# A change to a kernel

A Trainium2 kernel in Tile for eight cores. Each change is traced through the code before it is run; then its result is given, and at the end why.

## The inputs

From the reference program:

~~~python
D_MODEL = 2048
BATCH = 1
SEQ = 256
DEPTH = 1
EPS = 1e-6
N_BRANCHES = 3
DSA_HEADS = 16
DSA_HEAD_DIM = 128
DSA_KV_RANK = 512
DSA_SCALE = DSA_HEAD_DIM ** -0.5
IDX_HEADS = 16
IDX_HEAD_DIM = 128
IDX_SCALE = IDX_HEAD_DIM ** -0.5
IDX_W_SCALE = IDX_HEADS ** -0.5
DSA_TOPK_MAX = 256
Q_BLOCK = 128
SSD_EXPAND = 2
SSD_INNER = SSD_EXPAND * D_MODEL
SSD_HEAD_DIM = 64
SSD_HEADS = SSD_INNER // SSD_HEAD_DIM
SSD_GROUPS = 8
SSD_STATE = 128
SSD_CONV = 4
SSD_CHUNK = 128
MEM_LEN = 256
MEM_HEADS = 4
MEM_HEAD_DIM = 512
FFN_DIM = 5632
FFN_CONV = 3
DSA_Q_COLS = DSA_HEADS * DSA_HEAD_DIM
IDX_Q_COLS = IDX_HEADS * IDX_HEAD_DIM
SSD_BC_COLS = SSD_GROUPS * SSD_STATE
SSD_XBC_COLS = SSD_INNER + 2 * SSD_BC_COLS
MEM_COLS = MEM_HEADS * MEM_HEAD_DIM
GATE_COLS = N_BRANCHES * D_MODEL
IN_SPLITS = (DSA_Q_COLS, DSA_KV_RANK, IDX_Q_COLS, IDX_HEAD_DIM, IDX_HEADS,
             SSD_INNER, SSD_XBC_COLS, SSD_HEADS, MEM_COLS, GATE_COLS)
IN_COLS = sum(IN_SPLITS)
~~~

The reference program's inputs, by name, type and shape, before any split over the cores:

~~~text
x: bfloat16 [1, 256, 2048]
mem: bfloat16 [1, 256, 2048]
pre_mix_g: bfloat16 [1, 2048]
w_in: bfloat16 [1, 2048, 23248]
kv_norm_g: bfloat16 [1, 512]
w_uk: bfloat16 [1, 16, 128, 512]
w_uv: bfloat16 [1, 16, 512, 128]
ssd_conv_w: bfloat16 [1, 4, 6144]
ssd_conv_b: bfloat16 [1, 6144]
dt_bias: bfloat16 [1, 64]
a_log: bfloat16 [1, 64]
d_skip: bfloat16 [1, 64]
ssd_norm_g: bfloat16 [1, 4096]
mem_norm_g: bfloat16 [1, 2048]
w_mem_k: bfloat16 [1, 2048, 2048]
w_mem_v: bfloat16 [1, 2048, 2048]
w_br_a: bfloat16 [1, 2048, 2048]
w_br_b: bfloat16 [1, 4096, 2048]
w_br_c: bfloat16 [1, 2048, 2048]
w_out: bfloat16 [1, 2048, 2048]
post_mix_g: bfloat16 [1, 2048]
pre_ffn_g: bfloat16 [1, 2048]
w_up: bfloat16 [1, 2048, 11264]
ffn_conv_w: bfloat16 [1, 3, 11264]
ffn_conv_b: bfloat16 [1, 11264]
w_down: bfloat16 [1, 5632, 2048]
post_ffn_g: bfloat16 [1, 2048]
~~~

## The kernel

This version passes the check below. Parts that the changes do not touch are left out, as marked.

~~~python
from concourse import mybir
import concourse.bass as bass
ALL8 = ("core_a", "core_b", "hbm")
G = [list(range(8))]
F32 = mybir.dt.float32
BF = mybir.dt.bfloat16
AF = mybir.ActivationFunctionType
OP = mybir.AluOpType
AX = mybir.AxisListType
NEG = -1.0e30
TAKEN = -3.0e38
EPS = 1e-6
# ... lines 13 to 38 left out
def kernel(tc, ins, outs):
    nc = tc.nc
    V, S, P, T = nc.vector, nc.scalar, nc.gpsimd, nc.tensor
    ds = bass.ds
    with (
        tc.sbuf_pool(name="cst", bufs=1) as cst,
        tc.sbuf_pool(name="m1p", bufs=12) as m1p,
        tc.sbuf_pool(name="m2p", bufs=8) as m2p,
        tc.sbuf_pool(name="w4p", bufs=2) as w4p,
        tc.sbuf_pool(name="wts", bufs=8) as wts,
        tc.sbuf_pool(name="big", bufs=6) as big,
        tc.sbuf_pool(name="wrk", bufs=2) as wrk,
# ... lines 51 to 53 left out
    ):
        S.preload_act_table_set("exp_and_others")
        def b8(name, shape, dt=BF):
            return big.tile(shape, dt, name=name, tag="b8", padded_shape=None)
        def mm_ps(name, shape, dt=F32):
            return pmm.tile(shape, dt, name=name, tag="mm")
# ... lines 60 to 62 left out
            return pat.tile(shape, dt, name=name, tag="at")
# ... lines 64 to 68 left out
        def kview(ap):
            return ap.rearrange("(t p) n -> p t n", p=128)
        V0 = cst.tile([16, 128], BF, name="V0")
        nc.sync.dma_start(out=V0[:], in_=ins["pre_mix_g"][0, :].rearrange("(j p) -> j p", p=128))
        x_sb = b8("x_sb", [128, 2, 2048])
        for hf in range(2):
            for tb in range(2):
                nc.sync.dma_start(out=x_sb[:, tb, hf * 1024:(hf + 1) * 1024], in_=ins["x"][0, tb * 128:(tb + 1) * 128, hf * 1024:(hf + 1) * 1024])
        spid = nc.sync.partition_id()
        V1 = cst.tile([24, 128], BF, name="V1")
        S.dma_start(out=V1[0:16, :], in_=ins["mem_norm_g"][0, :].rearrange("(j p) -> j p", p=128))
        S.dma_start(out=V1[16:20, :], in_=ins["kv_norm_g"][0, :].rearrange("(j p) -> j p", p=128))
        S.dma_start(out=V1[20:24, :], in_=ins["ssd_norm_g"][0, :].rearrange("(j p) -> j p", p=128))
# ... lines 82 to 89 left out
        trib = cst.tile([128, 128], BF, name="trib")
        V.tensor_copy(trib[:], tri[:])
        cau = cst.tile([128, 128], F32, name="cau")
        P.memset(cau[:], 0.0)
        P.affine_select(out=cau[:], in_=cau[:], pattern=[[-1, 128]], compare_op=OP.is_ge, fill=NEG, base=0, channel_multiplier=1)
# ... lines 95 to 100 stand in the diff
        P.dma_start(out=VB[16:24, :], in_=cw[0, :, 4096:6144].rearrange("k (a c) -> k a c", a=2)[:, :, ds(gpid * 128, 128)])
        P.dma_start(out=VB[24:28, :], in_=cb_[0, ds(gpid * 512, 512)].rearrange("(j p) -> j p", p=128))
        P.dma_start(out=VB[28:30, :], in_=cb_[0, 4096:6144].rearrange("(a c) -> a c", a=2)[:, ds(gpid * 128, 128)])
        vb = cst.tile([128, 24], BF, name="vb")
        P.dma_start(out=vb[:, 0:8], in_=ins["dt_bias"][0, :].partition_broadcast(128))
        P.dma_start(out=vb[:, 8:16], in_=ins["a_log"][0, :].partition_broadcast(128))
        P.dma_start(out=vb[:, 16:24], in_=ins["d_skip"][0, :].partition_broadcast(128))
        def wtile(name, parts, eng=None, pin=False):
            t = wts.tile([128, 16, 256], BF, name=name, tag="w")
            o = 0
            for src, n in parts:
                d = (eng or nc.sync).dma_start(out=t[:, :, o:o + n], in_=kview(src))
# ... lines 113 to 116 left out
        def win(base, mul, off, n):
            return w_in[0, :, ds(spid * mul + (base + off), n)]
        w_xs = [wts.tile([128, 16, 256], BF, name=f"w_xs{i}", tag="w") for i in range(2)]
        for i in range(2):
            for hf in range(2):
                nc.sync.dma_start(out=w_xs[i][:, hf * 8:(hf + 1) * 8, :], in_=kview(w_in[0, hf * 1024:(hf + 1) * 1024, ds(spid * 512 + (C_XS + i * 256), 256)]))
        wsm = w4p.tile([128, 16, 90], BF, name="wsm", tag="w4")
        nc.sync.dma_start(out=wsm[:, :, 26:90], in_=kview(win(C_KV, 64, 0, 64)))
        nc.sync.dma_start(out=wsm[:, :, 0:16], in_=kview(win(C_KI, 16, 0, 16)))
        nc.sync.dma_start(out=wsm[:, :, 16:18], in_=kview(win(C_WI, 2, 0, 2)))
        nc.sync.dma_start(out=wsm[:, :, 18:26], in_=kview(win(C_DT, 8, 0, 8)))
        w_qi = wts.tile([128, 16, 256], BF, name="w_qi", tag="w")
        for hf in range(2):
            nc.sync.dma_start(out=w_qi[:, hf * 8:(hf + 1) * 8, :], in_=kview(w_in[0, hf * 1024:(hf + 1) * 1024, ds(spid * 256 + C_QI, 256)]))
        w_bc = wtile("w_bc", [(win(C_B, 128, 0, 128), 128), (win(C_C, 128, 0, 128), 128)])
        hT = b8("hT", [128, 16, 256])
        lT = b8("lT", [128, 16, 256])
        mem_sb = [b8(f"mem_sb{t}", [128, 2048]) for t in range(2)]
        wu = ins["w_up"]
        w_u = [{}, {}]
        def load_u(off, half, held=False):
            t = wts.tile([128, 16, 256], BF, name=f"w_u{half}_{off}", tag="w")
            if held:
# ... lines 140 to 145 stand in the diff
        w_d = {}
        def load_d(j0, j1, eng, held=False):
            t = wts.tile([128, j1 - j0, 8, 256], BF, name=f"w_d{j0}", tag="w")
            if held:
                hold(t[0:1, 0, 0, 0:2])
            for j in range(j0, j1):
                (eng.dma_start(out=t[:, j - j0], in_=wd_r[:, j * 128:(j + 1) * 128, :].rearrange("r p n -> p r n")))
                for r in range(8):
                    w_d[(r, j)] = t[:, j - j0, r, :]
# ... lines 155 to 160 left out
        for t in range(2):
            V.tensor_reduce(out=sel[:, t, t * 16:(t + 1) * 16], in_=idf[:].rearrange("p (r a) -> p a r", r=8), axis=AX.X, op=OP.add)
        epsc = cst.tile([128, 1], F32, name="epsc")
        V.memset(epsc[:], EPS)
        def rsqrt(dst, src, n, mul, name, dstb=None):
            t = wrk.tile([128, n], F32, name=name, tag="rs")
            S.activation(out=t[:], in_=src, func=AF.Ln, scale=mul, bias=epsc[:])
            if dstb is not None:
                S.activation(out=dstb, in_=t[:], func=AF.Exp, scale=-0.5)
            S.activation(out=dst, in_=t[:], func=AF.Exp, scale=-0.5)
        I32 = mybir.dt.int32
        def nrsqrt(dst, src, n, mul, name, E=V):
            a = wrk.tile([128, n], F32, name=name + "a", tag="nr", bufs=6)
            y = wrk.tile([128, n], F32, name=name + "y", tag="nr", bufs=6)
            t = wrk.tile([128, n], F32, name=name + "t", tag="nr", bufs=6)
            V.tensor_scalar(out=a[:], in0=src, scalar1=mul, scalar2=EPS, op0=OP.mult, op1=OP.add)
            V.tensor_scalar(out=y[:].bitcast(I32), in0=a[:].bitcast(I32), scalar1=1, scalar2=None, op0=OP.logical_shift_right)
            V.tensor_scalar(out=y[:].bitcast(I32), in0=y[:].bitcast(I32), scalar1=-1, scalar2=0x5F3759DF, op0=OP.mult, op1=OP.add)
            V.tensor_scalar(out=a[:], in0=a[:], scalar1=-0.5, scalar2=None, op0=OP.mult)
            for i in range(3):
                E.tensor_tensor(out=t[:], in0=y[:], in1=y[:], op=OP.mult)
                E.tensor_tensor(out=t[:], in0=t[:], in1=a[:], op=OP.mult)
                if E is P:
                    P.tensor_scalar(out=t[:], in0=t[:], scalar1=1.5, scalar2=None, op0=OP.add)
                    P.tensor_tensor(out=y[:] if i < 2 else dst, in0=t[:], in1=y[:], op=OP.mult)
                    continue
                V.scalar_tensor_tensor(out=y[:] if i < 2 else dst, in0=t[:], scalar=1.5, in1=y[:], op0=OP.add, op1=OP.mult)
        def sumsq(src, name, pin=False):
            ss = cst.tile([128, 2], F32, name=name + "ss")
            d0 = wrk.tile([128, 2048], BF, name=name + "d0", tag="dd", bufs=1)
            i0 = S.activation(out=d0[:], in_=src[0], func=AF.Square, accum_out=ss[:, 0:1])
            d1 = w4p.tile([128, 2048], BF, name=name + "d1", tag="w4")
            i1 = V.scalar_tensor_tensor(out=d1[:], in0=src[1], scalar=1.0, in1=src[1], op0=OP.mult, op1=OP.mult, accum_out=ss[:, 1:2])
# ... lines 194 to 214 left out
        ET = mybir.EngineType
        xT = cst.tile([128, 16, 256], BF, name="xT")
        x_v = [x_sb[:, 0, :], x_sb[:, 1, :]]
        with tc.manual_schedule(engines={ET.PE, ET.Activation, ET.DVE}):
# ... lines 219 to 234 left out
            for g in range(4):
# ... lines 236 to 238 left out
                S.copy(xT[:, 4 * g:4 * g + 4, :], hps[g][:])
# ... lines 240 to 243 left out
            xps = mm_ps("xbc0", [128, 2, 256])
# ... lines 245 to 249 left out
            for ci, (src, c0, c1) in enumerate(((hT, 26, 90), (hT, 0, 26), (lT, 0, 26))):
                for tb in range(2):
                    for k in range(16):
                        T.matmul(spt[:, tb, c0:c1], lhsT=src[:, k, tb * 128:(tb + 1) * 128], rhs=wsm[:, k, c0:c1], start=(ci == 0 and tb == 0 and k == 0), stop=(ci != 1 and k == 15), skip_group_check=True)
# ... lines 254 to 263 left out
        def gather(dst, src, pat_, rearr=False, sizes=None):
            with tc.collective(replica_groups=G, shared_outs=[dst], sems=1) as cc:
                (recv,) = cc.sems
                kw = {"rearrange": pat_} if rearr else {"repeat": pat_}
                inc = cc.remote_dma_broadcast_einops(dst, src, remote_sem=recv, sizes=sizes, **kw)
                cc.wait_inc(recv, inc, acquire=[dst])
        def multi(dsts):
            return tc.collective(replica_groups=G, shared_outs=[d for d in dsts], sems=len(dsts))
        def bcast(cc, i, dst, src):
            return cc.remote_dma_broadcast_einops(dst, src, remote_sem=cc.sems[i], repeat="R p f -> S p R f")
        def softmax(src, n, nh, dst, name):
            mx = wrk.tile([128, nh], F32, name=name + "mx", tag="smx")
            V.tensor_reduce(out=mx[:], in_=src, axis=AX.X, op=OP.max, negate=True)
            sm = wrk.tile([128, nh], F32, name=name + "sm", tag="ssm")
            ex = wrk.tile([128, nh, 256], F32, name=name + "ex", tag="t2", bufs=5)
            for h in range(nh):
                S.activation(out=ex[:, h, 0:n], in_=src[:, h, :], func=AF.Exp, bias=mx[:, h:h + 1], accum_out=sm[:, h:h + 1])
# ... lines 281 to 283 left out
        V2 = cst.tile([48, 128], BF, name="V2")
        P.memset(V2[:], 0.0)
        def hold(ap):
            P.memset(ap, 0.0)
        def chunk(ps, w, rhs, j):
# ... lines 289 to 300 stand in the diff
        mid = tc.manual_schedule(engines={ET.DVE, ET.Activation})
        mid.__enter__()
        xsT = m2p.tile([128, 4, 256], BF, name="xsT", tag="m2")
        bcT = m1p.tile([128, 2, 256], BF, name="bcT", tag="m1")
        qip = mm_ps("qip", [128, 2, 256])
# ... lines 306 to 310 left out
        S.activation(out=Aneg[:], in_=vb[:, 8:16], func=AF.Exp)
        kit = cst.tile([128, 2, 16], F32, name="kit")
        for tb in range(2):
            V.tensor_scalar(out=kit[:, tb, :], in0=spt[:, tb, 0:16], scalar1=rsx[:, tb:tb + 1], scalar2=None, op0=OP.mult)
        cks = m1p.tile([128, 2, 64], BF, name="cks", tag="m1")
        for tb in range(2):
# ... lines 317 to 320 left out
        with multi(kid) as cc:
            incs = [bcast(cc, tb, kid[tb], kit[:, tb, :]) for tb in range(2)]
            incs.append(bcast(cc, 2, ckG[:], cks[:].rearrange("p t c -> p (t c)")))
            for d in range(3):
                cc.wait_inc(cc.sems[d], incs[d], acquire=[kid[d]])
        w_z = [wts.tile([128, 8, 512], BF, name=f"w_z{i}", tag="w") for i in range(2)]
        hold(w_z[0][0:1, 0, 0:2])
        for i in range(2):
            nc.sync.dma_start(out=w_z[i][:], in_=kview(w_in[0, i * 1024:(i + 1) * 1024, ds(spid * 512 + C_Z, 512)]))
        for tb in range(2):
# ... lines 331 to 337 left out
        for tb in range(2):
            V.scalar_tensor_tensor(out=dtr[:, tb, :], in0=spt[:, tb, 18:26], scalar=rsx[:, tb:tb + 1], in1=vb[:, 0:8], op0=OP.mult, op1=OP.add)
        V.scalar_tensor_tensor(out=tmp16[:], in0=dtr[:], scalar=-1.0, in1=dtr[:], op0=OP.mult, op1=OP.max)
        S.activation(out=tmp16[:], in_=tmp16[:], func=AF.Exp, scale=-1.0)
        us, es, xrs = [], [], []
        for g, ps in ((0, xps), (1, xps1)):
            xr = m1p.tile([128, 2, 256], BF, name=f"xr{g}", tag="m1")
            V.tensor_tensor(out=xr[:], in0=ps[:], in1=bc(RB[:].unsqueeze(1), [128, 2, 256]), op=OP.mult)
            for j in range(2):
                ct = 2 * g + j
                u = wrk.tile([128, 256], F32, name=f"cu{ct}", tag="t1", bufs=8)
                S.activation(out=u[:], in_=xr[:, j, :], func=AF.Identity, scale=VBT[:, 12 + ct:13 + ct], bias=VBT[:, 24 + ct:25 + ct])
                us.append(u)
                xrs.append(xr)
        def tap(k, ct):
            sh = 3 - k
            V.scalar_tensor_tensor(out=us[ct][:, sh:256], in0=xrs[ct][:, ct % 2, 0:256 - sh], scalar=VBT[:, 4 * k + ct:4 * k + ct + 1], in1=us[ct][:, sh:256], op0=OP.mult, op1=OP.add)
        def act(ct):
            e = wrk.tile([128, 256], F32, name=f"ce{ct}", tag="t1", bufs=8)
# ... lines 357 to 360 left out
        V.tensor_scalar(out=tmp16[:], in0=tmp16[:], scalar1=1.0, scalar2=None, op0=OP.add)
        S.activation(out=tmp16[:], in_=tmp16[:], func=AF.Ln)
# ... lines 363 to 370 left out
        V.scalar_tensor_tensor(out=dt[:], in0=dtr[:], scalar=0.0, in1=tmp16[:], op0=OP.max, op1=OP.add)
        tap(0, 2)
        av = cst.tile([128, 2, 8], F32, name="av")
        V.scalar_tensor_tensor(out=av[:], in0=dt[:], scalar=-1.0, in1=bc(Aneg[:].unsqueeze(1), [128, 2, 8]), op0=OP.mult, op1=OP.mult)
# ... lines 375 to 378 left out
        V.tensor_tensor(out=avh[:, 1], in0=av[:], in1=avh[:, 0], op=OP.subtract)
        tap(1, 3)
        V.tensor_tensor(out=av[:], in0=avh[:, 0], in1=avh[:, 1], op=OP.add)
# ... lines 382 to 386 left out
        for tb in range(2):
            r_ = rsx[:, tb:tb + 1]
            V.tensor_scalar(out=wi[:, tb, :], in0=spt[:, tb, 16:18], scalar1=r_, scalar2=r_, op0=OP.mult, op1=OP.mult)
        V.tensor_scalar(out=wi[:], in0=wi[:], scalar1=(128 ** -0.5) * 0.25, scalar2=None, op0=OP.mult)
# ... lines 391 to 395 left out
        V.tensor_scalar(out=rsq[:, 0:2], in0=rsx[:], scalar1=512 ** -0.5, scalar2=None, op0=OP.mult)
        V.tensor_scalar(out=rsq[:, 2:4], in0=rsx[:], scalar1=128 ** -0.5, scalar2=None, op0=OP.mult)
        rhx = cst.tile([128, 2], F32, name="rhx")
        V.tensor_scalar(out=rhx[:], in0=rsx[:], scalar1=0.5, scalar2=None, op0=OP.mult)
# ... lines 400 to 430 left out
            ys = wrk.tile([128, 512], BF, name=f"ys{c}", tag="t1", bufs=8)
# ... lines 432 to 436 left out
                yb = wrk.tile([128, 512], BF, name=f"yb{c}", tag="t1", bufs=8)
# ... lines 438 to 468 left out
        for tb in range(2):
            sq = wrk.tile([128, 8, 64], BF, name=f"ksq{tb}", tag="t1", bufs=8)
# ... lines 471 to 482 left out
        for tb in range(2):
# ... lines 484 to 487 left out
        V.tensor_tensor(out=xr2[:], in0=xps2[:], in1=bc(RB[:].unsqueeze(1), [128, 2, 256]), op=OP.mult)
        cu = [wrk.tile([128, 256], F32, name=f"cu{4 + j}", tag="t1", bufs=8) for j in range(2)]
# ... lines 490 to 493 left out
        for tb in range(2):
# ... lines 495 to 498 left out
            t0 = wrk.tile([128, 256], F32, name=f"ix0{tb}", tag="t1", bufs=8)
            t1 = wrk.tile([128, 256], F32, name=f"ix1{tb}", tag="t1", bufs=8)
# ... lines 501 to 507 left out
        S.activation(out=eac[:], in_=acp[:, 1, :], func=AF.Exp)
        nacum = cst.tile([128, 2, 8], F32, name="nacum")
        V.tensor_scalar(out=nacum[:], in0=acp[:], scalar1=-1.0, scalar2=None, op0=OP.mult)
# ... lines 511 to 534 left out
        def load_g(i, held=False):
# ... lines 536 to 541 left out
        for tb in range(2):
# ... lines 543 to 548 left out
        ce = [wrk.tile([128, 256], F32, name=f"ce{4 + j}", tag="t1", bufs=8) for j in range(2)]
# ... lines 550 to 558 left out
        for tb in range(2):
            for r in range(4):
                T.transpose(ckTp[:, r, tb * 128:(tb + 1) * 128], ckn[:, tb, 2 * r:2 * r + 2, :].rearrange("p a b -> p (a b)"), idb[:])
        V.tensor_tensor(out=ckT[:], in0=ckTp[:], in1=bc(VT1[:, 32:36].unsqueeze(2), [128, 4, 256]), op=OP.mult)
# ... lines 563 to 566 left out
            yv = m1p.tile([128, 512], BF, name=f"yd{c}", tag="m1")
# ... lines 568 to 591 left out
        wk = [m1p.tile([32, 256], F32, name=f"wk{i}", tag="m1") for i in range(2)]
# ... lines 593 to 625 left out
        V.tensor_scalar(out=val[:], in0=sc0[:], scalar1=0.1 * NEG, scalar2=None, op0=OP.is_gt)
        V.scalar_tensor_tensor(out=val[:], in0=cur[:], scalar=TAKEN, in1=val[:], op0=OP.is_equal, op1=OP.mult)
        mk = cst.tile([32, 256], BF, name="mk")
        V.tensor_scalar(out=mk[:], in0=val[:], scalar1=-NEG, scalar2=NEG, op0=OP.mult, op1=OP.add)
# ... lines 630 to 641 left out
        g3b = cst.tile([128, 256], BF, name="g3b")
        nc.sync.dma_start(out=g3b[:], in_=ins["post_ffn_g"][0, :].partition_broadcast(128))
        fw, fb = ins["ffn_conv_w"], ins["ffn_conv_b"]
        for half in range(2):
# ... lines 646 to 650 left out
        w_dt = w4p.tile([128, 4, 256], BF, name="w_dt", tag="w4b")
# ... lines 652 to 668 left out
        for h in range(2):
            for r2 in range(2):
# ... lines 671 to 673 left out
                for r in range(2):
                    rr = 2 * r2 + r
# ... lines 676 to 680 left out
        qmT = m1p.tile([128, 2, 256], BF, name="qmT", tag="m1")
# ... lines 682 to 684 left out
        msG = b8("msG", [128, 8, 512])
        oaG = b8("oaG", [128, 2, 8, 256])
        ad = [obG[0][:], obG[1][:], msG[:], oaG[:, 0], oaG[:, 1]]
        kmT = m1p.tile([128, 2, 256], BF, name="kmT", tag="m1")
        def km():
            V.tensor_tensor(out=kmT[:], in0=kps[:], in1=bc(RBm[:].unsqueeze(1), [128, 2, 256]), op=OP.mult)
        incs = []
        with multi(ad) as cc:
            ssd_norm(cc, incs, km)
# ... lines 694 to 696 left out
            for tb in range(2):
# ... lines 698 to 702 left out
                ssb = wrk.tile([128, 2, 256], F32, name=f"ssb{tb}", tag="t2", bufs=5)
                V.scalar_tensor_tensor(out=ssb[:, :, 0:n], in0=sps[:, :, 0:n], scalar=rsq[:, 2 + tb:3 + tb], in1=bc(mka[:, tb, 0:n].unsqueeze(1), [128, 2, n]), op0=OP.mult, op1=OP.add)
                sbs.append(ssb)
            exs = []
            for tb in range(2):
                n = 128 * (tb + 1)
                mx = wrk.tile([128, 2], F32, name=f"atmx{tb}", tag="smx")
                V.tensor_reduce(out=mx[:], in_=sbs[tb][:, :, 0:n], axis=AX.X, op=OP.max, negate=True)
                sm = wrk.tile([128, 2], F32, name=f"atsm{tb}", tag="ssm")
                ex = wrk.tile([128, 2, 256], F32, name=f"atex{tb}", tag="t2", bufs=5)
                for h in range(2):
                    S.activation(out=ex[:, h, 0:n], in_=sbs[tb][:, h, 0:n], func=AF.Exp, bias=mx[:, h:h + 1], accum_out=sm[:, h:h + 1])
                exs.append((ex, sm))
            for tb in range(2):
                n = 128 * (tb + 1)
                ex, sm = exs[tb]
                pb = wrk.tile([128, 2, 256], BF, name=f"pb{tb}", tag="t1", bufs=8)
# ... lines 720 to 722 left out
                pbs.append(pb)
            msp = m1p.tile([128, 2, 256], BF, name="msp", tag="m1")
            mps = tr_ps("mps", [128, 2, 256], F32)
            for tb in range(2):
                for j in range(2):
                    T.matmul(mps[:, tb, :], lhsT=qmT[:, j, tb * 128:(tb + 1) * 128], rhs=kmT[:, j, :], start=(j == 0), stop=(j == 1))
            for tb in range(2):
                S.activation(out=msp[:, tb, :], in_=mps[:, tb, :], func=AF.Copy, scale=rsq[:, tb:tb + 1])
            m_inc = bcast(cc, 2, msG[:], msp[:].rearrange("p t k -> p (t k)"))
# ... lines 732 to 738 stand in the diff
                for h in range(2):
                    for kb in range(tb + 1):
                        T.transpose(pTp[:, h, kb, tb * 128:(tb + 1) * 128], pbs[tb][:, h, kb * 128:(kb + 1) * 128], idb[:])
            V.tensor_copy(pT[:, :, 0, :], pTp[:, :, 0, :])
            V.tensor_copy(pT[:, :, 1, 128:256], pTp[:, :, 1, 128:256])
            vmps = mm_ps("vmps", [128, 2, 256])
# ... lines 745 to 749 left out
            oaT = m1p.tile([128, 2, 256], BF, name="oaT", tag="m1")
# ... lines 751 to 754 left out
            for h in range(2):
                V.tensor_copy(oaT[:, h, :], oap[:, h, :])
                incs.append(bcast(cc, 3 + h, oaG[:, h], oaT[:, h, :]))
            vm_mm(1)
            w_bra = wts.tile([128, 16, 256], BF, name="w_bra", tag="w")
            hold(w_bra[0:1, 0, 0:2])
# ... lines 761 to 768 stand in the diff
        T.transpose(VTCp[:], VC[:], idb[0:20, 0:20])
        VTC = cst.tile([128, 20], F32, name="VTC")
        V.tensor_copy(VTC[:], VTCp[:])
        V.tensor_scalar(out=VTC[:, 16:18], in0=VTC[:, 16:18], scalar1=0.5, scalar2=None, op0=OP.mult)
        msum = m2p.tile([128, 2, 256], F32, name="msum", tag="m2")
        V.tensor_tensor(out=msum[:].rearrange("p t k -> p (t k)").unsqueeze(1), in0=msG[:, ds(sl, 1), :], in1=msG[:, ds(sl + 1, 1), :], op=OP.add)
        mp = m1p.tile([128, 2, 256], BF, name="mp", tag="m1")
        softmax(msum[:], 256, 2, mp, "mem")
# ... lines 777 to 786 stand in the diff
            for tb in range(2):
# ... lines 788 to 796 stand in the diff
                after()
# ... lines 798 to 805 stand in the diff
        def oc_mm():
            for tb in range(2):
                for j in range(2):
                    for mb in range(2):
                        T.matmul(ocp[:, tb, j, :], lhsT=vm[:, mb, j * 128:(j + 1) * 128], rhs=mpT[:, mb, tb * 128:(tb + 1) * 128], start=(mb == 0), stop=(mb == 1))
        w_o = wts.tile([128, 16, 256], BF, name="w_o", tag="w")
        def oc_send():
            with multi([ocG[:, 0], ocG[:, 1]]) as cc:
                incs = []
                for tb in range(2):
                    S.copy(ocT[tb][:], ocp[:, tb])
# ... lines 817 to 823 stand in the diff
            return slice(tb * 128, tb * 128 + 128)
        def branch(ws, src, ks, name, mid_=None, at_=(1, 0)):
            ps = mm_ps(name, [128, 2, 128])
            for j in range(2):
                for k in range(ks):
                    if mid_ and (j, k) == at_:
                        mid_()
                    T.matmul(ps[:, j, :], lhsT=ws[k // 16][:, k % 16, j * 128:(j + 1) * 128], rhs=src(k), start=(k == 0), stop=(k == ks - 1))
            return ps
        def gated(ps, g, tb, dst, acc=None, hook=None):
            gv = sg[:, g, :].rearrange("p (j q) -> p j q", j=2)[:, :, tok(tb)]
            if acc is None:
                V.scalar_tensor_tensor(out=dst[:], in0=gv, scalar=1.0, in1=ps[:], op0=OP.add, op1=OP.mult)
                return
            tm = wrk.tile([128, 2, 128], F32, name=f"tm{g}{tb}", tag="t1", bufs=8)
            V.scalar_tensor_tensor(out=tm[:], in0=gv, scalar=1.0, in1=ps[:], op0=OP.add, op1=OP.mult)
            if hook:
                hook()
            V.tensor_tensor(out=dst[:], in0=tm[:], in1=acc[:], op=OP.add)
        def br_b(tb, mid_=None):
            ps = branch(w_brb, lambda k: obG[(k % 4) // 2][:, k // 4, (k % 2) * 256 + tb * 128:(k % 2) * 256 + tb * 128 + 128], 32, f"brb{tb}", mid_)
            mg = wrk.tile([128, 2, 128], F32, name=f"mg{tb}", tag="t1", bufs=8)
            gated(ps, 1, tb, mg)
            return mg
        def br_a_mm(tb):
            return branch([w_bra], lambda k: oaG[:, k % 2, k // 2, tok(tb)], 16, f"bra{tb}")
        def br_a_ev(tb, ps, mg):
            m2 = wrk.tile([128, 2, 128], F32, name=f"mgx{tb}", tag="t1", bufs=8)
            gated(ps, 0, tb, m2, mg)
            return m2
        mG = b8("mG", [128, 2, 8, 256])
        def br_c_mm(tb, mid_=None):
            return branch([w_brc], lambda k: ocG[:, tb, k // 2, (k % 2) * 128:(k % 2) * 128 + 128], 16, f"brc{tb}", mid_, (1, 9))
        def br_c_ev(tb, ps, mg, load):
            mgb = m1p.tile([128, 2, 128], BF, name=f"mgb{tb}", tag="m1")
            gated(ps, 2, tb, mgb, mg)
            with multi([mG[:, tb]]) as cc:
                inc = bcast(cc, 0, mG[:, tb], mgb[:].rearrange("p j q -> p (j q)"))
                load()
                cc.wait_inc(cc.sems[0], inc, acquire=[mG[:, tb]])
# ... lines 864 to 871 stand in the diff
            for tb in range(2):
                T.transpose(ps[:, j, tb * 128:(tb + 1) * 128], x_own[:, tb, j * 128:(j + 1) * 128], idb[:])
        V.tensor_copy(xoT[:], ps[:])
        VT2p = tr_ps("VT2p", [128, 48])
# ... lines 876 to 878 left out
        gate0(1)
        yG = [b8(f"yG{tb}", [128, 8, 256]) for tb in range(2)]
        ysG = [cst.tile([128, 8, 3], F32, name=f"ysG{tb}") for tb in range(2)]
        qs = [w4p.tile([128, 3, 2, 128], BF, name=f"qs{tb}", tag="w4") for tb in range(2)]
        ygT = [m1p.tile([128, 2, 128], BF, name=f"ygT{tb}", tag="m1") for tb in range(2)]
        ysm = [cst.tile([128, 3], F32, name=f"ysm{tb}") for tb in range(2)]
        yst = {}
        def y_mm(tb):
            ps = mm_ps(f"yps{tb}", [128, 2, 128])
# ... lines 888 to 892 left out
        def y_ev(tb, ps):
            ymsg = m1p.tile([128, 2, 128], BF, name=f"ymsg{tb}", tag="m1")
            for j in range(2):
                V.tensor_scalar(out=ymsg[:, j, :], in0=ps[:, j, :], scalar1=VTC[:, 16 + j:17 + j], scalar2=VTC[:, 18 + j:19 + j], op0=OP.mult, op1=OP.mult)
            for j in range(2):
                S.activation(out=ygT[tb][:, j, :], in_=ps[:, j, :], func=AF.Copy, scale=VTC[:, 16 + j:17 + j])
            S.activation(out=qs[tb][:, 0], in_=ps[:], func=AF.Square, scale=0.5)
            S.activation(out=qs[tb][:, 2], in_=ygT[tb][:], func=AF.Square)
# ... lines 901 to 904 left out
        def y_send(tb, ymsg, around, load):
            ds_ = [yG[tb][:], ysG[tb][:]]
            with multi(ds_) as cc:
                incs = [bcast(cc, 0, ds_[0], ymsg[:].rearrange("p j q -> p (j q)"))]
                def stat():
                    stps = at_ps(f"stps{tb}", [128, 3])
                    for s_ in range(3):
                        for j in range(2):
                            T.matmul(stps[:, s_:s_ + 1], lhsT=qs[tb][:, s_, j, :], rhs=ones[:], start=(j == 0), stop=(j == 1))
                    V.tensor_copy(ysm[tb][:], stps[:])
                    incs.append(bcast(cc, 1, ds_[1], ysm[tb][:]))
                    load()
                around(stat)
                for d in range(2):
                    cc.wait_inc(cc.sems[d], incs[d], acquire=[ds_[d]])
        x1o = m1p.tile([128, 2, 256], BF, name="x1o", tag="m1")
# ... lines 921 to 924 left out
        xgv = xT[:].rearrange("p (r j) q -> p r j q", j=2)
        def y_stat(tb):
            V.tensor_reduce(out=ystat[tb][:], in_=ysG[tb][:].rearrange("p r s -> p s r"), axis=AX.X, op=OP.add)
            rsqrt(ra[tb][:], ystat[tb][:, 0:1], 1, 1.0 / 2048, f"rat{tb}", rab[tb][:])
        def y_add_a(tb):
# ... lines 930 to 933 left out
            yst[("RA", tb)] = RA
        def y_add(tb, hook=None):
            RA = yst[("RA", tb)]
            yr = b8(f"yr{tb}", [128, 16, 128])
            yv = yG[tb][:].rearrange("p r (j q) -> p (r j) q", j=2)
            def add(g):
                rr = slice(4 * g, 4 * g + 4)
                V.tensor_tensor(out=xg2T[:, rr, tok(tb)], in0=yr[:, rr, :], in1=xg2T[:, rr, tok(tb)], op=OP.add)
            t2 = cst.tile([128, 1], F32, name=f"t2{tb}")
            rest = [lambda: V.tensor_tensor(out=t2[:], in0=ra[tb][:], in1=ystat[tb][:, 2:3], op=OP.mult),
                    lambda: V.scalar_tensor_tensor(out=t2[:], in0=ystat[tb][:, 1:2], scalar=2.0, in1=t2[:], op0=OP.mult, op1=OP.add),
                    lambda: V.tensor_tensor(out=t2[:], in0=t2[:], in1=ra[tb][:], op=OP.mult),
                    lambda: V.tensor_tensor(out=t2[:], in0=t2[:], in1=ssx[:, tb:tb + 1], op=OP.add)]
            for g in range(4):
                rr = slice(4 * g, 4 * g + 4)
                V.tensor_tensor(out=yr[:, rr, :], in0=yv[:, rr, :], in1=bc(RA[:].unsqueeze(1), [128, 4, 128]), op=OP.mult)
                if g % 2:
                    add(g - 1)
                    rest[g - 1]()
                    add(g)
# ... lines 954 to 962 left out
            yst[("hl", tb)] = hl
        def rb_rows(tb):
            hl = yst[("hl", tb)]
# ... lines 966 to 969 left out
            V.tensor_copy(RBf[tb][:], rp[:])
        def x1_own(tb):
            ygk = tr_ps(f"ygk{tb}", [128, 256])
            for j in range(2):
# ... lines 974 to 988 stand in the diff
        fs = [[m1p.tile([128, 2, 128], BF, name=f"f{tb}{i}", tag="m1") for i in range(3)] for tb in range(2)]
        usj = [m2p.tile([128, 2, 256], BF, name=f"us{j}", tag="m2") for j in range(5)]
        ust = m2p.tile([128, 256], BF, name="ust", tag="m2")
        fGs = [b8(f"f{i}G", [128, 2, 8, 256]) for i in range(3)]
        RBf = [None, None]
        def up_pair01(tb):
            pss = [mm_ps(f"up{j}{tb}", [128, 2, 128]) for j in range(2)]
            for g in range(4):
                for j in range(2):
                    for k in range(4 * g, 4 * g + 4):
                        for s_ in range(2):
                            T.matmul(pss[j][:, s_, :], lhsT=wup(s_, j, k), rhs=xg2T[:, k, tok(tb)], start=(k == 0 and s_ == 0), stop=(k == 15), skip_group_check=True)
            return pss
        def up_mm(j, tb, mid_=None):
            if j < 5:
                ps = mm_ps(f"up{j}{tb}", [128, 2, 128])
                for s_ in range(2):
                    if s_ and mid_:
                        mid_()
                    for k in range(16):
                        T.matmul(ps[:, s_, :], lhsT=wup(s_, j, k), rhs=xg2T[:, k, tok(tb)], start=(k == 0), stop=(k == 15))
                return ps
            ps = mm_ps(f"upt{tb}", [128, 128])
            for s_ in range(2):
                for k in range(16):
                    T.matmul(ps[s_ * 64:s_ * 64 + 64, :], lhsT=w_u[s_][448][:, k, 192:256], rhs=xg2T[:, k, tok(tb)], start=(k == 0), stop=(k == 15))
            return ps
        def tap_rng(tb, sh):
            return (slice(sh, 128), slice(0, 128 - sh)) if tb == 0 else (slice(0, 128), slice(128 - sh, 256 - sh))
        est = {}
        def ea(j, tb, ps):
            us = usj[j]
            V.tensor_tensor(out=us[:, :, tok(tb)], in0=ps[:], in1=bc(RBf[tb][:].unsqueeze(1), [128, 2, 128]), op=OP.mult)
            u = wrk.tile([128, 2, 128], F32, name=f"u{j}{tb}", tag="t1", bufs=8)
            for h in range(2):
                c2, cb2 = 20 * h + 10 + j, 20 * h + 15 + j
                S.activation(out=u[:, h, :], in_=us[:, h, tok(tb)], func=AF.Identity, scale=VT2[:, c2:c2 + 1], bias=VT2[:, cb2:cb2 + 1])
            est[(j, tb)] = u
        def eb(j, tb):
            us, u = usj[j], est[(j, tb)]
            for sh, c in ((1, 5 + j), (2, j)):
                o, i_ = tap_rng(tb, sh)
                for h in range(2):
                    V.scalar_tensor_tensor(out=u[:, h, o], in0=us[:, h, i_], scalar=VT2[:, 20 * h + c:20 * h + c + 1], in1=u[:, h, o], op0=OP.mult, op1=OP.add)
        def ec(j, tb):
            u = est[(j, tb)]
            ga = wrk.tile([128, 128], F32, name=f"ga{j}{tb}", tag="t1", bufs=8)
# ... lines 1036 to 1040 left out
        def ta(tb, ps):
            V.tensor_tensor(out=ust[:, tok(tb)], in0=ps[:], in1=RBf[tb][:], op=OP.mult)
            u = wrk.tile([128, 128], F32, name=f"ut{tb}", tag="t1", bufs=8)
            S.activation(out=u[:], in_=ust[:, tok(tb)], func=AF.Identity, scale=VT2[:, 42:43], bias=VT2[:, 43:44])
            est[(5, tb)] = u
        def tb_(tb):
            u = est[(5, tb)]
            for sh, c in ((1, 41), (2, 40)):
                o, i_ = tap_rng(tb, sh)
                V.scalar_tensor_tensor(out=u[:, o], in0=ust[:, i_], scalar=VT2[:, c:c + 1], in1=u[:, o], op0=OP.mult, op1=OP.add)
            ga = wrk.tile([128, 128], F32, name=f"gat{tb}", tag="t1", bufs=8)
            S.activation(out=ga[0:64, :], in_=u[0:64, :], func=AF.Gelu_apprx_tanh)
            uv = wrk.tile([128, 128], F32, name=f"uvt{tb}", tag="t1", bufs=8)
            V.tensor_copy(uv[0:64, :], u[64:128, :])
            est[(5, tb)] = (ga, uv)
        def td(tb):
            ga, uv = est[(5, tb)]
# ... lines 1058 to 1063 stand in the diff
            finc[d] = bcast(fcc[0], d, fx[d], fs[tb][i][:].rearrange("p j q -> p (j q)"))
        def rest_loads():
            load_h(448, 1, 1, held=True)
            for j0, j1 in ((0, 2), (2, 4), (4, 5)):
                load_d(j0, j1, nc.sync)
        for tb in range(2):
# ... lines 1070 to 1074 left out
        ym = y_ev(1, y_mm(1))
        def mid_y(stat):
            yst["p"] = up_mm(2, 0)
            stat()
            eb(0, 0)
            ea(2, 0, yst["p"])
            eb(1, 0)
        y_send(1, ym, mid_y, rest_loads)
# ... lines 1083 to 1091 left out
        fblk = multi(fx)
        fcc[0] = fblk.__enter__()
# ... lines 1094 to 1118 left out
        finc[6] = bcast(fcc[0], 6, fx[6], x1o[:].rearrange("p t n -> p (t n)"))
# ... lines 1120 to 1131 left out
        def pack(tb):
            f2v = fGs[2][:, tb].rearrange("p (b a) f -> p b a f", a=2)
            V.tensor_copy(f2v[64:128, :, 0, 128:256], f2v[0:64, :, 1, 128:256])
# ... lines 1135 to 1137 left out
        fcc[0].wait_inc(fcc[0].sems[2], finc[2], acquire=[fx[2]])
        pack(0)
# ... lines 1140 to 1143 left out
        ed(3, 1)
        fgather(1, 1)
        tb_(1)
        ed(4, 1)
        td(1)
# ... lines 1149 to 1198 stand in the diff
        order.__exit__(None, None, None)
~~~

## The check

Each version is built for the chip and then run in the instruction-level simulator with its race detector on. The run must end, and the outputs must be finite and agree with the reference within bounds. A version can fail by a data race, a semaphore race, a deadlock, NaN or inf, wrong values, a read of memory that it has not written, or a refusal by the build. The simulator fills memory that was never written with NaN and refuses most reads of bytes that still belong to an earlier tile. Tile gives a tile its slot at its first write; tiles of one tag take their slots in the order in which the code first writes them, while other ready work may be reordered; a deadlock over slots is found when the kernel is built.

## Change 1, to the kernel above

~~~diff
--- before.py
+++ after.py
@@ -95,6 +95,8 @@
         tneg = cst.tile([128, 128], BF, name="tneg")
         V.tensor_scalar(out=tneg[:], in0=tri[:], scalar1=-1.0, scalar2=-NEG, op0=OP.add, op1=OP.mult)
         gpid = nc.gpsimd.partition_id()
+        vpid = nc.vector.partition_id()
+        sl = (vpid // 2) * 2
         VB = cst.tile([30, 128], BF, name="VB")
         cw, cb_ = ins["ssd_conv_w"], ins["ssd_conv_b"]
         P.dma_start(out=VB[0:16, :], in_=cw[0, :, ds(gpid * 512, 512)].rearrange("k (j p) -> k j p", p=128))
@@ -140,6 +142,13 @@
                 hold(t[0:1, 0, 0:2])
             nc.sync.dma_start(out=t[:], in_=kview(wu[0, :, ds(spid * 704 + (5632 * half + off), 256)]))
             w_u[half][off] = t
+        def load_h(off, half, hf, held=False):
+            if off not in w_u[half]:
+                w_u[half][off] = wts.tile([128, 16, 256], BF, name=f"w_u{half}_{off}", tag="w")
+            t = w_u[half][off]
+            if held:
+                hold(t[0:1, hf * 8, 0:2])
+            nc.sync.dma_start(out=t[:, hf * 8:(hf + 1) * 8, :], in_=kview(wu[0, hf * 1024:(hf + 1) * 1024, ds(spid * 704 + (5632 * half + off), 256)]))
         def wup(half, j, k):
             c = (0, 128, 0, 128, 64)[j]
             return w_u[half][(0, 256, 448)[j // 2]][:, k, c:c + 128]
@@ -289,12 +298,12 @@
             for k in range(16):
                 T.matmul(ps[:, j, :], lhsT=w[:, k, j * 128:(j + 1) * 128], rhs=rhs[:, k, :], start=(k == 0), stop=(k == 15))
         sg = cst.tile([128, 3, 512], BF, name="sg")
-        def gate(i, mid=None):
+        def gate_mm(i):
             ps = mm_ps(f"gp{i}", [128, 2, 256])
             chunk(ps, w_g[i], hT, 0)
-            if mid:
-                mid()
             chunk(ps, w_g[i], hT, 1)
+            return ps
+        def gate_ev(i, ps):
             eg = wrk.tile([128, 2, 256], F32, name=f"eg{i}", tag="t2", bufs=5)
             V.tensor_tensor(out=eg[:], in0=ps[:], in1=bc(RB[:].unsqueeze(1), [128, 2, 256]), op=OP.mult)
             S.activation(out=sg[:, i, :], in_=eg[:].rearrange("p j q -> p (j q)"), func=AF.Tanh, scale=0.5)
@@ -732,7 +741,7 @@
             for i in range(2):
                 incs.append(bcast(cc, i, obG[i][:], obT[:, 2 * i:2 * i + 2, :].rearrange("p j q -> p (j q)")))
             incs.append(m_inc)
-            gate(1)
+            gate_ev(1, gate_mm(1))
             mid.__exit__(None, None, None)
             pTp = tr_ps("pTp", [128, 2, 2, 256])
             for tb in range(2):
@@ -761,8 +770,6 @@
             nc.sync.dma_start(out=w_bra[:], in_=kview(ins["w_br_a"][0]))
             for d, dst in enumerate(ad):
                 cc.wait_inc(cc.sems[d], incs[d], acquire=[dst])
-        vpid = nc.vector.partition_id()
-        sl = (vpid // 2) * 2
         tail = tc.manual_schedule(engines={ET.DVE, ET.Activation})
         tail.__enter__()
         VTCp = tr_ps("VTCp", [128, 20])
@@ -777,10 +784,6 @@
         vm = m1p.tile([128, 2, 256], BF, name="vm", tag="m1")
         for mb in range(2):
             S.activation(out=vm[:, mb, :], in_=vmps[:, mb, :], func=AF.Copy, scale=rsm[:, mb:mb + 1])
-        xg2T = xT
-        for k in range(16):
-            V.tensor_scalar(out=xg2T[:, k, :], in0=xT[:, k, :], scalar1=VTC[:, k:k + 1], scalar2=None, op0=OP.mult)
-        gate(2)
         mpT = m1p.tile([128, 2, 256], BF, name="mpT", tag="m1")
         def mp_t():
             mpTp = tr_ps("mpTp", [128, 2, 256])
@@ -788,9 +791,11 @@
                 for mb in range(2):
                     T.transpose(mpTp[:, mb, tb * 128:(tb + 1) * 128], mp[:, tb, mb * 128:(mb + 1) * 128], idb[:])
             V.tensor_copy(mpT[:], mpTp[:])
-        def gate0(tb, after=None):
+        def gate0(tb, mid_=None, after=None):
             ps = mm_ps(f"gp0{tb}", [128, 2, 128])
             for j in range(2):
+                if j and mid_:
+                    mid_()
                 for k in range(16):
                     T.matmul(ps[:, j, :], lhsT=w_g[0][:, k, j * 128:(j + 1) * 128], rhs=hT[:, k, tb * 128:(tb + 1) * 128], start=(k == 0), stop=(k == 15))
             if after:
@@ -798,8 +803,8 @@
             eg = wrk.tile([128, 2, 128], F32, name=f"eg0{tb}", tag="t1", bufs=8)
             V.tensor_tensor(out=eg[:], in0=ps[:], in1=bc(RB[:, tb * 128:(tb + 1) * 128].unsqueeze(1), [128, 2, 128]), op=OP.mult)
             S.activation(out=sg[:, 0, :].rearrange("p (j q) -> p j q", j=2)[:, :, tb * 128:(tb + 1) * 128], in_=eg[:], func=AF.Tanh, scale=0.5)
-        mp_t()
-        gate0(0)
+        gp2 = gate_mm(2)
+        gate0(0, mp_t, lambda: gate_ev(2, gp2))
         ocG = b8("ocG", [128, 2, 8, 256])
         ocT = [m1p.tile([128, 2, 128], BF, name=f"ocT{tb}", tag="m1") for tb in range(2)]
         ocp = at_ps("ocp", [128, 2, 2, 128])
@@ -817,7 +822,6 @@
                     incs.append(bcast(cc, tb, ocG[:, tb], ocT[tb][:].rearrange("p j q -> p (j q)")))
                 hold(w_o[0:1, 0, 0:2])
                 nc.sync.dma_start(out=w_o[:], in_=kview(ins["w_out"][0]))
-                load_u(0, 0)
                 for tb in range(2):
                     cc.wait_inc(cc.sems[tb], incs[tb], acquire=[ocG[:, tb]])
         def tok(tb):
@@ -864,8 +868,11 @@
         oc_mm()
         oc_send()
         mg_0 = br_b(0)
+        xg2T = xT
+        for k in range(16):
+            V.tensor_scalar(out=xg2T[:, k, :], in0=xT[:, k, :], scalar1=VTC[:, k:k + 1], scalar2=None, op0=OP.mult)
         mg_0 = br_a_ev(0, br_a_mm(0), mg_0)
-        br_c_ev(0, br_c_mm(0), mg_0, lambda: load_u(0, 1, held=True))
+        br_c_ev(0, br_c_mm(0), mg_0, lambda: (load_u(0, 0, held=True), load_h(0, 1, 0)))
         xoT = m1p.tile([128, 2, 256], BF, name="xoT", tag="m1")
         ps = tr_ps("xop", [128, 2, 256])
         for j in range(2):
@@ -974,15 +981,7 @@
                 T.transpose(ygk[:, j * 128:(j + 1) * 128], ygT[tb][:, j, :], idb[:])
             V.scalar_tensor_tensor(out=x1o[:, tb, :], in0=ygk[:], scalar=ra[tb][:], in1=x_own[:, tb, :], op0=OP.mult, op1=OP.add)
         mg_1 = br_b(1, lambda: yst.update(ym=y_ev(0, y_mm(0))))
-        def load_h(off, half, hf, held=False):
-            if off not in w_u[half]:
-                w_u[half][off] = wts.tile([128, 16, 256], BF, name=f"w_u{half}_{off}", tag="w")
-            t = w_u[half][off]
-            if held:
-                hold(t[0:1, hf * 8, 0:2])
-            nc.sync.dma_start(out=t[:, hf * 8:(hf + 1) * 8, :], in_=kview(wu[0, hf * 1024:(hf + 1) * 1024, ds(spid * 704 + (5632 * half + off), 256)]))
-        load_h(256, 0, 0)
-        y_send(0, yst["ym"], lambda stat: (stat(), yst.update(m=br_a_mm(1)), yst.update(m=br_a_ev(1, yst["m"], mg_1))), lambda: (load_h(256, 0, 1, held=True), load_u(256, 1)))
+        y_send(0, yst["ym"], lambda stat: (stat(), yst.update(m=br_a_mm(1)), yst.update(m=br_a_ev(1, yst["m"], mg_1))), lambda: (load_h(0, 1, 1, held=True), load_u(256, 0), load_u(256, 1)))
         y_stat(0)
         ps = br_c_mm(1, lambda: y_add_a(0))
         y_add(0, lambda: br_c_ev(1, ps, yst["m"], lambda: (load_u(448, 0, held=True), load_h(448, 1, 0))))
@@ -1058,6 +1057,10 @@
             V.tensor_tensor(out=fs[tb][2][0:64, 1, :], in0=ga[0:64, :], in1=uv[0:64, :], op=OP.mult)
         x1G = b8("x1G", [128, 8, 512])
         fx = [fGs[i][:, tb] for tb in range(2) for i in range(3)] + [x1G[:]]
+        fG0 = b8("fG0", [128, 8, 256])
+        fG1 = b8("fG1", [128, 2, 8, 128])
+        fsG = [cst.tile([128, 8, tb + 1], F32, name=f"fsG{tb}") for tb in range(2)]
+        fx += [fG0[:], fsG[0][:], fG1[:, 0], fG1[:, 1], fsG[1][:]]
         fcc, finc = [None], {}
         def fgather(i, tb):
             d = 3 * tb + i
@@ -1149,50 +1152,58 @@
         fgather(2, 1)
         for d in (0, 1, 3, 4, 5, 6):
             fcc[0].wait_inc(fcc[0].sems[d], finc[d], acquire=[fx[d]])
-        fblk.__exit__(None, None, None)
         S.preload_act_table_set("natural_log_exp_and_others")
-        dps = [mm_ps(f"dps{tb}", [128, 256]) for tb in range(2)]
-        def down(tb):
-            for j in range(6):
+        def down(ps, tb, js, c0, c1):
+            for j in js:
                 c = (j % 2) * 128
                 for r in range(8 if j < 5 else 4):
                     lh = fGs[j // 2][:, tb, r if j < 5 else 2 * r, c:c + 128]
-                    T.matmul(dps[tb][:], lhsT=lh, rhs=w_d[(r, j)] if j < 5 else w_dt[:, r, :], start=(j == 0 and r == 0), stop=(j == 5 and r == 3))
-        fGt = []
+                    w = w_d[(r, j)] if j < 5 else w_dt[:, r, :]
+                    T.matmul(ps[:], lhsT=lh, rhs=w[:, c0:c1], start=(j == 0 and r == 0), stop=(j == 5 and r == 3))
+        cc = fcc[0]
+        fss = [cst.tile([128, tb + 1], F32, name=f"fss{tb}") for tb in range(2)]
+        def fout(ps, d, c0, c1, acc):
+            n = c1 - c0
+            fmsg = m1p.tile([128, n], BF, name=f"fmsg{d}", tag="m1")
+            sq = wrk.tile([128, n], BF, name=f"fsq{d}", tag="t1", bufs=8)
+            V.tensor_tensor(out=fmsg[:], in0=ps[:], in1=g3b[:, c0:c1], op=OP.mult)
+            finc[d] = bcast(cc, d, fx[d], fmsg[:])
+            S.activation(out=sq[:], in_=ps[:], func=AF.Square, accum_out=acc)
+        dps0 = mm_ps("dps0", [128, 256])
+        down(dps0, 0, range(6), 0, 256)
+        fout(dps0, 7, 0, 256, fss[0][:])
+        finc[8] = bcast(cc, 8, fx[8], fss[0][:])
+        pack(1)
+        dps1 = [mm_ps(f"dps1{h}", [128, 128]) for h in range(2)]
+        for js in (range(4), range(4, 6)):
+            for h in range(2):
+                down(dps1[h], 1, js, h * 128, h * 128 + 128)
+                if js[0]:
+                    fout(dps1[h], 9 + h, h * 128, h * 128 + 128, fss[1][:, h:h + 1])
+        finc[11] = bcast(cc, 11, fx[11], fss[1][:])
+        for d in range(7, 12):
+            cc.wait_inc(cc.sems[d], finc[d], acquire=[fx[d]])
+        fblk.__exit__(None, None, None)
         for tb in range(2):
-            fGt.append((b8(f"fG{tb}", [128, 8, 256]), cst.tile([128, 8, 1], F32, name=f"fsG{tb}")))
-        fd = [t[:] for p in fGt for t in p]
-        with multi(fd) as cc:
-            incs = []
-            for tb in range(2):
-                down(tb)
-                fmsg = m1p.tile([128, 256], BF, name=f"fmsg{tb}", tag="m1")
-                fss = cst.tile([128, 1], F32, name=f"fss{tb}")
-                sq = wrk.tile([128, 256], BF, name=f"fsq{tb}", tag="t1", bufs=8)
-                V.tensor_tensor(out=fmsg[:], in0=dps[tb][:], in1=g3b[:], op=OP.mult)
-                incs.append(bcast(cc, 2 * tb, fd[2 * tb], fmsg[:]))
-                S.activation(out=sq[:], in_=dps[tb][:], func=AF.Square, accum_out=fss[:])
-                incs.append(bcast(cc, 2 * tb + 1, fd[2 * tb + 1], fss[:]))
-                if tb == 0:
-                    pack(1)
-            for d in range(4):
-                cc.wait_inc(cc.sems[d], incs[d], acquire=[fd[d]])
-        for tb in range(2):
-            fG, fsG = fGt[tb]
             fst = cst.tile([128, 1], F32, name=f"fst{tb}")
-            fsj = cst.tile([128, 8], F32, name=f"fsj{tb}")
-            S.activation(out=fsj[:], in_=fsG[:].rearrange("p r s -> p (r s)"), func=AF.Copy, accum_out=fst[:])
+            fsj = cst.tile([128, 8 * (tb + 1)], F32, name=f"fsj{tb}")
+            S.activation(out=fsj[:], in_=fsG[tb][:].rearrange("p r s -> p (r s)"), func=AF.Copy, accum_out=fst[:])
             rc = cst.tile([128, 1], F32, name=f"rc{tb}")
             rsqrt(rc[:], fst[:], 1, 1.0 / 2048, f"rct{tb}")
             ot = b8(f"ot{tb}", [128, 8, 256])
             for hf in (0, 1, 2, 3):
                 rr = slice(2 * hf, 2 * hf + 2)
-                x1v = x1G[:, rr, tb * 256:(tb + 1) * 256]
+                if tb == 0:
+                    x1v, fv, ov = x1G[:, rr, 0:256], fG0[:, rr, :], ot[:, rr, :]
+                else:
+                    x1v = x1G[:, rr, 256:512].rearrange("p r (h n) -> p r h n", h=2)
+                    fv = fG1[:, :, rr, :].rearrange("p h r n -> p r h n")
+                    ov = ot[:, rr, :].rearrange("p r (h n) -> p r h n", h=2)
                 if hf % 2 == 0:
-                    V.scalar_tensor_tensor(out=ot[:, rr, :], in0=fG[:, rr, :], scalar=rc[:], in1=x1v, op0=OP.mult, op1=OP.add)
+                    V.scalar_tensor_tensor(out=ov, in0=fv, scalar=rc[:], in1=x1v, op0=OP.mult, op1=OP.add)
                 else:
-                    S.activation(out=ot[:, rr, :], in_=fG[:, rr, :], func=AF.Copy, scale=rc[:])
-                    V.tensor_tensor(out=ot[:, rr, :], in0=ot[:, rr, :], in1=x1v, op=OP.add)
+                    S.activation(out=ov, in_=fv, func=AF.Copy, scale=rc[:])
+                    V.tensor_tensor(out=ov, in0=ov, in1=x1v, op=OP.add)
                 nc.sync.dma_start(out=outs[0][0, tb * 128:(tb + 1) * 128, hf * 512:(hf + 1) * 512], in_=ot[:, rr, :].rearrange("p r n -> p (r n)"))
         tail.__exit__(None, None, None)
         pe_order.__exit__(None, None, None)
~~~

### Trace

1. Hunks, in order.
 - Setup: `vpid` and `sl` move up to the setup code (a Vector register expression).
 - `load_h` moves up beside `load_u` (tag "w", 8 slots).
 - `gate` splits into `gate_mm` (PSUM tag "mm") and `gate_ev` (tag "t2", writes `sg`).
 - `gate(1)` becomes `gate_ev(1, gate_mm(1))`.
 - The old `vpid`/`sl` lines go. The `xg2T` scaling and `gate(2)` leave the point after `vm`.
 - `gate0` gains `mid_`; `mp_t` and `gate_ev(2, gp2)` run inside it.
 - `load_u(0, 0)` leaves `oc_send`. The scaling lands after `br_b(0)`. Load lambdas change in `br_c_ev(0)` and `y_send(0)`.
 - `fx` grows from 7 to 12 entries: `fG0`, `fsG`, `fG1`.
 - The down projection moves inside `fblk`. Token block 1 splits into two 128-column halves, with new views at the end.

2. `sl` is used in `msG[:, ds(sl, 1), :]` and `ds(sl + 1, 1)` by a Vector instruction, and it still comes from `nc.vector.partition_id()`. For core 5, `sl` = 4, so rows 4 and 5 are read, as before. Whether an unprinted line rebinds the name between the two places cannot be seen.

3. `gate_mm(1)` then `gate_ev(1, ...)` gives the same order as before with `mid=None`. `gp2 = gate_mm(2)` takes one "mm" slot and `gp00` another. `vmps` was read by the `vm` activations earlier in code order.
 - Could PE and Vector wait on each other? PE order: gp2 (32 matmuls), gp00 j=0 (16), four transposes into `mpTp`, gp00 j=1 (16). Vector order: softmax work, `mpT` copy, gate-2 multiply, gate-0 multiply. The transposes need `mp`, which precedes them on Vector and ACT and needs none of these matmuls. No cycle arises.
 - For j=1, `start` clears the written-bits of the `gp00` bank. The j=0 group is complete by then, and by the Trainium skill's PSUM page bits are cleared but data is not, so the j=0 result stands.
 - `sg[:, 2, :]` is written in `gate0(0)`; its first reader is `gated(ps, 2, ...)` in `br_c_ev(0)`. Ordered.

4. `xg2T = xT` now binds after `br_b(0)`. The printed users are `y_add`, `up_pair01` and `up_mm`, all called later. Sixteen Vector ops scale `xT[:, k, :]` by `VTC[:, k:k+1]`; `VTC[:, 0:16]` is written well before. The printed code between the old place and the new one (`mp_t`, `gate0`, `oc_mm`, `oc_send`, `br_b`) reads no `xT`. `y_add` adds into it afterwards, and the up matmuls follow that. Nothing reads an unscaled value.

5. Weight slots. Is the tile order on tag "w" altered? Old first writes: u0_0 (in `oc_send`), u1_0, u0_256, u1_256, u0_448, u1_448, then `w_d`. New: u0_0 by `hold` in `br_c_ev(0)`, u1_0 by `load_h(0, 1, 0)`, then u0_256, u1_256, u0_448, u1_448. The sequence is the same, only later.
 - Space at u1_0: w_g0, two `w_brb` tiles, `w_bra`, `w_brc`, `w_o` and u0_0 make 7, and u1_0 makes 8. w_g1 and w_g2 were finished by `gate_mm(1)` and `gate_mm(2)`.
 - u0_256 needs another: w_g0 ends at `gate0(1)`, which stands before `y_send(0)`. u1_256 needs a `w_brb` slot, whose last use `br_b(1)` also stands before `y_send(0)`. u0_448 can take the other `w_brb` slot. No load waits for a matmul that itself needs that load.
 - `load_h(0, 1, 0)` writes k 0..7 and `load_h(0, 1, 1, held=True)` memsets `t[0:1, 8, 0:2]`, then fills k 8..15. The memset lies in the half that the following DMA overwrites, a write-after-write that Tile orders. Every byte that `wup(1, 0..1, k)` reads is written by the lines preceding its use.

6. Collective indices. `fx` is 0..5 for `fGs`, 6 for `x1G`, 7 for `fG0`, 8 for `fsG[0]`, 9 and 10 for `fG1[:, 0]` and `fG1[:, 1]`, 11 for `fsG[1]`. `multi(fx)` reads `fx` after the `+=`, so there are 12 semaphores. Sends: `fout(dps0, 7, ...)`, `finc[8]`, `fout(dps1[h], 9 + h, ...)`, `finc[11]`. Waits: 2, then 0, 1, 3, 4, 5, 6, then 7..11. Each of the 12 is waited once, on its own increment.
 - Shapes: source [128,256] into [128,8,256]; [128,1] into [128,8,1]; [128,128] into [128,8,128]; [128,2] into [128,8,2]. All fit "R p f -> S p R f".
 - `down` now reads `fGs` before the block exits. Was that covered by the exit? Each `wait_inc` acquires its own `fx[d]`, and `pack(0)` already reads `fGs[2][:, 0]` inside the block on that basis.

7. b8 slots, `bufs=6`. On entry the block holds three `fGs`, `x1G`, `fG0` and `fG1`: six tiles, all slots. Formerly it held four. Is another b8 tile first written while all are held? `ot0` and `ot1` come after `fblk.__exit__` and after the last `down`, so slots of `fGs` are free. The candidates are `yG1` and `yr1`, used by `y_add(1)`. `yG1` is filled in `y_send(1)`, before entry. If `y_add(1)` stood after entry, `yr1` would be a seventh tile and the build would find a cycle. Its call is not printed: lines 1083 to 1091 precede entry and 1094 to 1118 follow it. No printed line puts a seventh tile inside.

8. Down matmuls. dps0: j 0..5, start at (0,0), stop at (5,3). For dps1: js = 0..3 with h=0, then h=1, then js = 4, 5 with h=0 and h=1. `js[0]` is 0 and then 4, so `fout` runs only after the second part. The two open groups are separate "mm" tiles, and PSUM tiles are padded to a bank, so neither `start` clears the other's bits. `pack(1)` comes before dps1 reads j=4, 5 and after wait 5. For j=5, `w_dt[:, r, :]` with r 0..3 is sliced [:, 0:128] and [:, 128:256]; legal.
 - Three "mm" tiles over time, two live at once as in `up_pair01`; dps0 frees after its Square.
 - `fss[1]` columns 0 and 1 are written by two Squares before send 11. `fss[0]` is whole before send 8.

9. Sources: `fmsg7`, `fmsg9`, `fmsg10` on tag "m1" with six `fs` tiles and `x1o` make 10 of 12 slots. `fsq` tiles fit "t1".

10. Final views. `x1v` = x1G[:, rr, 256:512] as [128,2,2,128]; `fv` from `fG1` [128,2,2,128] with steps r 128, h 1024, n 1; `ov` matches. Element (r,h,n) pairs column 256+h*128+n of row r with half h. All are SBUF operands of three free dims on dim-0 partitions. `fsG[1]` flattens to 16 values and `fsj1` is [128,16]. The sum of both halves over 8 cores covers 2048 columns, which the 1/2048 factor expects.

11. The riskiest new access is the early claim of `fG0` and `fG1`, which fills all six b8 slots. The printed lines put every other b8 first write before entry or after exit, apart from the unprinted call of `y_add(1)`; a build-time slot cycle would be the failure there. Everything else closes on printed writes and waits. The forecast is a pass.

Verdict before the run: it passes the check (chance of passing: 69 in 100).

### Result

The version was refused by the build.

~~~text
AssertionError: scalar_tensor_tensor: in0 lowers to [[2048, 128], [128, 2], [1024, 2], [1, 128]], which has 3 free dimensions of more than one element; the compiler back end takes at most two besides the partition dimension (contiguous dimensions merge: slice or rearrange the operand so that they do, or issue one scalar_tensor_tensor per outer index) (the compiler back end: "ScalarTensorTensor instruction requires 2D or 3D inputs")
~~~

## Trying a fix

The message rejects `in0` of a `scalar_tensor_tensor`: `[2048, 128]` is the partition dimension, and `[128, 2]`, `[1024, 2]`, `[1, 128]` are three free dimensions, where two are allowed. That is `fv` for `tb == 1`. In `fG1`, [128, 2, 8, 128], a row r is 128 elements apart and a half h is 8 * 128 = 1024 apart. After the rearrange to "p r h n", 128 columns do not reach the next half, so nothing merges. `ov` and `x1v` do merge, because their halves are adjacent. The new `fv` line set the fault off; step 10 accepted the three dimensions. A repair needs one instruction per half, leaving the gather layout alone. The `S.activation` for odd `hf` reads the same view, so it is split as well.

~~~diff
--- before.py
+++ after.py
@@ -1194,15 +1194,14 @@
             for hf in (0, 1, 2, 3):
                 rr = slice(2 * hf, 2 * hf + 2)
-                if tb == 0:
-                    x1v, fv, ov = x1G[:, rr, 0:256], fG0[:, rr, :], ot[:, rr, :]
-                else:
-                    x1v = x1G[:, rr, 256:512].rearrange("p r (h n) -> p r h n", h=2)
-                    fv = fG1[:, :, rr, :].rearrange("p h r n -> p r h n")
-                    ov = ot[:, rr, :].rearrange("p r (h n) -> p r h n", h=2)
-                if hf % 2 == 0:
-                    V.scalar_tensor_tensor(out=ov, in0=fv, scalar=rc[:], in1=x1v, op0=OP.mult, op1=OP.add)
-                else:
-                    S.activation(out=ov, in_=fv, func=AF.Copy, scale=rc[:])
-                    V.tensor_tensor(out=ov, in0=ov, in1=x1v, op=OP.add)
+                n = 256 // (tb + 1)
+                for h in range(tb + 1):
+                    fv = fG0[:, rr, :] if tb == 0 else fG1[:, h, rr, :]
+                    x1v = x1G[:, rr, tb * 256 + h * n:tb * 256 + (h + 1) * n]
+                    ov = ot[:, rr, h * n:(h + 1) * n]
+                    if hf % 2 == 0:
+                        V.scalar_tensor_tensor(out=ov, in0=fv, scalar=rc[:], in1=x1v, op0=OP.mult, op1=OP.add)
+                    else:
+                        S.activation(out=ov, in_=fv, func=AF.Copy, scale=rc[:])
+                        V.tensor_tensor(out=ov, in0=ov, in1=x1v, op=OP.add)
                 nc.sync.dma_start(out=outs[0][0, tb * 128:(tb + 1) * 128, hf * 512:(hf + 1) * 512], in_=ot[:, rr, :].rearrange("p r n -> p (r n)"))
         tail.__exit__(None, None, None)
~~~

Each operand now has at most two free dimensions, r and n. For `tb == 1` the two passes cover columns 0..127 and 128..255 of `ot`, paired with columns 256..383 and 384..511 of `x1G`, so every byte the output DMA reads is written. No tile or slot is added. The refusal came before scheduling results were shown, so a slot cycle over the six b8 tiles, resting on the unprinted call of `y_add(1)`, remains the main risk. Chance of passing: 70 in 100.

The patched version passed the check.

The run confirms that the patched version builds and agrees with the reference; it was not run on a chip. The patch cures the fault for the check and keeps the split halves and their gathers. No run tested the split of `S.activation` and `V.tensor_tensor` alone, so their need is not proven. "A repair needs one instruction per half" is too narrow: one per row r would also leave two free dimensions.

## Why change 1 failed

The rule comes from the message: a `scalar_tensor_tensor` takes at most two free dimensions of more than one element besides the partition dimension, counted after contiguous ones merge. Before the change both token blocks used a tile of [128, 8, 256], so `fG[:, rr, :]` with two rows was one contiguous run of 512 elements, and `x1v` had two free dimensions.

On a chip. The build refuses this version, so no program exists and nothing reaches a chip.

The trace in hindsight. Step 10 went wrong. It wrote down the decisive pattern, "`fv` from `fG1` [128,2,2,128] with steps r 128, h 1024, n 1", and closed with "All are SBUF operands of three free dims on dim-0 partitions". It checked that elements paired up and assumed that three free dimensions are acceptable to `scalar_tensor_tensor`; the merge of neighbouring dimensions was never tried. Two neighbouring free dimensions of these operands merge when the outer step equals the inner step times the inner count.

By that test only `fv` keeps three free dimensions: `x1v` merges to two and `ov` to one.

Step 11 was wrong that "Everything else closes on printed writes and waits": the refusal turns on an operand's shape, which no write or wait settles. It named the b8 slot cycle as the riskiest place, and the forecast of the try kept that as its main risk. The patched version keeps the same six b8 tiles, the three `fGs`, `x1G`, `fG0` and `fG1`, and passes the check, so that fear was not borne out.

To carry over. When a change gives a `scalar_tensor_tensor` a new view, for instance of a buffer split into halves, write each operand as [step, count] pairs, merge the contiguous ones and count the free dimensions that remain: the build takes at most two.
